# TensorE order in the expert-block loop: the down projection is issued in two halves around the transpose of the next block's tokens

A Trainium2 kernel in raw Bass, reviewed for correctness before it was run.

## The reference

~~~python
import jax, jax.numpy as jnp
from jax import lax
import numpy as np
D_MODEL = 1024
BATCH = 1
SEQ = 512
DEPTH = 1
DEC_BATCH = 8
DEC_SEQ = 1
PAST_LEN = 2048
PAGE_SIZE = 128
HEAD_DIM = 64
MIX_WIDTH = D_MODEL
A_WIDTH = MIX_WIDTH // 2
A_GROUPS = A_WIDTH // HEAD_DIM
CHUNK = 128
B_WIDTH = MIX_WIDTH - A_WIDTH
B_HEADS = B_WIDTH // HEAD_DIM
KV_HEADS = 2
Q_PER_KV = B_HEADS // KV_HEADS
KV_WIDTH = KV_HEADS * HEAD_DIM
WINDOW = 128
IN_WIDTH = 2 * A_WIDTH + B_WIDTH + 2 * KV_WIDTH
N_EXPERTS = 32
TOP_K = 4
D_FF = D_MODEL
SWIGLU_ALPHA = 1.702
SWIGLU_LIMIT = 7.0
PLE_DIM = 256
MOE_BLOCK = 128
EPS = 1e-5
kernel_name = 'hymba_gmlp_swa_sink_moe_ple_step'
def rmsnorm(x, g):
    xf = x.astype(jnp.float32)
    y = xf * lax.rsqrt(jnp.mean(xf * xf, axis=-1, keepdims=True) + EPS)
    return (y * g.astype(jnp.float32)).astype(x.dtype)
def layernorm(x, g, b):
    xf = x.astype(jnp.float32)
    mu = jnp.mean(xf, axis=-1, keepdims=True)
    xc = xf - mu
    y = xc * lax.rsqrt(jnp.mean(xc * xc, axis=-1, keepdims=True) + EPS)
    return (y * g.astype(jnp.float32) + b.astype(jnp.float32)).astype(x.dtype)
def alibi_slopes(n):
    return jnp.exp2(-8.0 * jnp.arange(1, n + 1, dtype=jnp.float32) / n)
def causal_spatial_weights(w_sp):
    mask = jnp.tril(jnp.ones((CHUNK, CHUNK), dtype=bool))
    return jnp.where(mask, w_sp, jnp.zeros_like(w_sp))
def chunk_mlp_prompt(u, v, w_sp, b_sp):
    b_, s_, _ = u.shape
    nc = s_ // CHUNK
    vc = v.reshape(b_, nc, CHUNK, A_GROUPS, HEAD_DIM)
    w = causal_spatial_weights(w_sp)
    mixed = jnp.einsum('gts,bcsgd->bctgd', w, vc) + b_sp.T[None, None, :, :, None]
    return u * mixed.reshape(b_, s_, A_WIDTH)
def chunk_mlp_sample(u, v, w_sp, b_sp):
    b_, n, _ = u.shape
    w = causal_spatial_weights(w_sp)[:, :n, :n]
    vg = v.reshape(b_, n, A_GROUPS, HEAD_DIM)
    mixed = jnp.einsum('gts,bsgd->btgd', w, vg) + b_sp[:, :n].T[None, :, :, None]
    return u * mixed.reshape(b_, n, A_WIDTH)
def sink_attention(q, k, v, dist, valid, sinks):
    b_, c_, lq = q.shape[:3]
    qg = q.reshape(b_, c_, lq, KV_HEADS, Q_PER_KV, HEAD_DIM)
    s = jnp.einsum('bcqkgd,bcskd->bckgqs', qg, k).astype(jnp.float32) * (HEAD_DIM ** -0.5)
    slopes = alibi_slopes(B_HEADS).reshape(KV_HEADS, Q_PER_KV, 1, 1)
    s = s - slopes * dist.astype(jnp.float32)[None, :, None, None]
    s = jnp.where(valid[None, :, None, None], s, jnp.finfo(jnp.float32).min)
    sink = jnp.broadcast_to(sinks.astype(jnp.float32).reshape(KV_HEADS, Q_PER_KV, 1, 1), s.shape[:-1] + (1,))
    p = jax.nn.softmax(jnp.concatenate([s, sink], axis=-1), axis=-1)[..., :-1]
    out = jnp.einsum('bckgqs,bcskd->bcqkgd', p.astype(v.dtype), v)
    return out.reshape(b_, c_, lq, B_WIDTH)
def swa_prompt(q, k, v, sinks):
    b_, s_ = q.shape[:2]
    nb = s_ // WINDOW
    qb = q.reshape(b_, nb, WINDOW, B_HEADS, HEAD_DIM)
    def with_prev(xs):
        xb = xs.reshape(b_, nb, WINDOW, KV_HEADS, HEAD_DIM)
        prev = jnp.pad(xb[:, :-1], ((0, 0), (1, 0), (0, 0), (0, 0), (0, 0)))
        return jnp.concatenate([prev, xb], axis=2)
    i = jnp.arange(WINDOW)[:, None]
    j = jnp.arange(2 * WINDOW)[None, :]
    dist = i + WINDOW - j
    blk = jnp.arange(nb)[:, None, None]
    valid = (dist >= 0) & (dist < WINDOW) & ((blk > 0) | (j >= WINDOW))
    out = sink_attention(qb, with_prev(k), with_prev(v), dist[None], valid, sinks)
    return out.reshape(b_, s_, B_WIDTH)
def swa_sample(q, k_new, v_new, cache_k, cache_v, sinks):
    w = cache_k.shape[1]
    n = q.shape[1]
    keys = jnp.concatenate([cache_k.astype(k_new.dtype), k_new], axis=1)
    vals = jnp.concatenate([cache_v.astype(v_new.dtype), v_new], axis=1)
    i = jnp.arange(n)[:, None]
    j = jnp.arange(w + n)[None, :]
    dist = i + w - j
    valid = (dist >= 0) & (dist < WINDOW)
    out = sink_attention(q[:, None], keys[:, None], vals[:, None], dist[None], valid[None], sinks)
    return out[:, 0], keys[:, -WINDOW:], vals[:, -WINDOW:]
def clamped_swiglu(hid):
    gate = jnp.minimum(hid[..., :D_FF], SWIGLU_LIMIT)
    up = jnp.clip(hid[..., D_FF:], -SWIGLU_LIMIT, SWIGLU_LIMIT)
    return (up + 1.0) * gate * jax.nn.sigmoid(SWIGLU_ALPHA * gate)
def moe(x, w_router, b_router, w_gu, b_gu, w_dn, b_dn):
    n, d = x.shape
    logits = x.astype(jnp.float32) @ w_router.astype(jnp.float32) + b_router.astype(jnp.float32)
    top_val, top_idx = lax.top_k(logits, TOP_K)
    gates = jax.nn.softmax(top_val, axis=-1)
    nk = n * TOP_K
    flat_e = top_idx.reshape(nk)
    flat_tok = jnp.arange(nk) // TOP_K
    flat_gate = gates.reshape(nk)
    order = jnp.argsort(flat_e)
    sorted_e = flat_e[order]
    counts = jnp.bincount(flat_e, length=N_EXPERTS)
    padded = (counts + MOE_BLOCK - 1) // MOE_BLOCK * MOE_BLOCK
    pad_end = jnp.cumsum(padded)
    pad_start = pad_end - padded
    start = jnp.cumsum(counts) - counts
    dest = pad_start[sorted_e] + jnp.arange(nk) - start[sorted_e]
    n_blocks = (nk + N_EXPERTS * (MOE_BLOCK - 1) + MOE_BLOCK - 1) // MOE_BLOCK
    n_rows = n_blocks * MOE_BLOCK
    row_tok = jnp.full((n_rows,), n, dtype=jnp.int32).at[dest].set(flat_tok[order].astype(jnp.int32))
    row_gate = jnp.zeros((n_rows,), x.dtype).at[dest].set(flat_gate[order].astype(x.dtype))
    block_e = jnp.minimum(jnp.searchsorted(pad_end, jnp.arange(n_blocks) * MOE_BLOCK, side='right'), N_EXPERTS - 1)
    x_pad = jnp.concatenate([x, jnp.zeros((1, d), x.dtype)], axis=0)
    xs = x_pad[row_tok].reshape(n_blocks, MOE_BLOCK, d)
    def expert_block(args):
        xb, e = args
        hid = xb @ w_gu[e] + b_gu[e]
        return clamped_swiglu(hid) @ w_dn[e] + b_dn[e]
    ys = lax.map(expert_block, (xs, block_e)).reshape(n_rows, d)
    out = jnp.zeros((n + 1, d), x.dtype).at[row_tok].add(ys * row_gate[:, None])
    return out[:n]
def layer_forward(h, ple, cache_k, cache_v, g_mix, w_in, ln_v_g, ln_v_b, w_sp, b_sp, sinks,
                  g_out_a, g_out_b, w_o, g_moe, w_router, b_router, w_gu, b_gu, w_dn, b_dn,
                  g_ple, w_ple_gate, w_ple_proj):
    b_, s_, _ = h.shape
    z = rmsnorm(h, g_mix) @ w_in
    u = jax.nn.gelu(z[..., :A_WIDTH])
    va = layernorm(jax.nn.gelu(z[..., A_WIDTH:2 * A_WIDTH]), ln_v_g, ln_v_b)
    o = 2 * A_WIDTH
    q = z[..., o:o + B_WIDTH].reshape(b_, s_, B_HEADS, HEAD_DIM)
    o = o + B_WIDTH
    k = z[..., o:o + KV_WIDTH].reshape(b_, s_, KV_HEADS, HEAD_DIM)
    vb = z[..., o + KV_WIDTH:].reshape(b_, s_, KV_HEADS, HEAD_DIM)
    if cache_k is None:
        ya = chunk_mlp_prompt(u, va, w_sp, b_sp)
        yb = swa_prompt(q, k, vb, sinks)
        new_k, new_v = k[:, -WINDOW:], vb[:, -WINDOW:]
    else:
        ya = chunk_mlp_sample(u, va, w_sp, b_sp)
        yb, new_k, new_v = swa_sample(q, k, vb, cache_k, cache_v, sinks)
    mix = jnp.concatenate([rmsnorm(ya, g_out_a), rmsnorm(yb, g_out_b)], axis=-1) @ w_o
    h = h + mix
    h = h + moe(rmsnorm(h, g_moe).reshape(b_ * s_, D_MODEL), w_router, b_router,
                w_gu, b_gu, w_dn, b_dn).reshape(b_, s_, D_MODEL)
    gate = jax.nn.sigmoid(rmsnorm(h, g_ple) @ w_ple_gate)
    h = h + gate * (ple.astype(h.dtype) @ w_ple_proj)
    return h, new_k, new_v, va
def setup_inputs(seed: int = 0) -> dict:
    key = jax.random.key(seed)
    ks = iter(jax.random.split(key, 32))
    def nrm(shape, scale):
        return scale * jax.random.normal(next(ks), shape, jnp.float32)
    L = DEPTH
    w = min(WINDOW, PAST_LEN)
    return {
        'x_prompt': nrm((BATCH, SEQ, D_MODEL), 1.0),
        'x_sample': nrm((DEC_BATCH, DEC_SEQ, D_MODEL), 1.0),
        'cache_swa_k': nrm((L, DEC_BATCH, w, KV_HEADS, HEAD_DIM), 1.0),
        'cache_swa_v': nrm((L, DEC_BATCH, w, KV_HEADS, HEAD_DIM), 1.0),
        'p_prompt': nrm((L, BATCH, SEQ, PLE_DIM), 1.0),
        'p_sample': nrm((L, DEC_BATCH, DEC_SEQ, PLE_DIM), 1.0),
        'g_mix': 1.0 + nrm((L, D_MODEL), 0.05),
        'w_in': nrm((L, D_MODEL, IN_WIDTH), D_MODEL ** -0.5),
        'ln_v_g': 1.0 + nrm((L, A_WIDTH), 0.05),
        'ln_v_b': nrm((L, A_WIDTH), 0.02),
        'w_sp': nrm((L, A_GROUPS, CHUNK, CHUNK), CHUNK ** -0.5),
        'b_sp': 1.0 + nrm((L, A_GROUPS, CHUNK), 0.05),
        'sinks': nrm((L, B_HEADS), 0.5),
        'g_out_a': 1.0 + nrm((L, A_WIDTH), 0.05),
        'g_out_b': 1.0 + nrm((L, B_WIDTH), 0.05),
        'w_o': nrm((L, MIX_WIDTH, D_MODEL), MIX_WIDTH ** -0.5),
        'g_moe': 1.0 + nrm((L, D_MODEL), 0.05),
        'w_router': nrm((L, D_MODEL, N_EXPERTS), D_MODEL ** -0.5),
        'b_router': nrm((L, N_EXPERTS), 0.01),
        'w_gu': nrm((L, N_EXPERTS, D_MODEL, 2 * D_FF), D_MODEL ** -0.5),
        'b_gu': nrm((L, N_EXPERTS, 2 * D_FF), 0.02),
        'w_dn': nrm((L, N_EXPERTS, D_FF, D_MODEL), D_FF ** -0.5),
        'b_dn': nrm((L, N_EXPERTS, D_MODEL), 0.02),
        'g_ple': 1.0 + nrm((L, D_MODEL), 0.05),
        'w_ple_gate': nrm((L, D_MODEL, D_MODEL), D_MODEL ** -0.5),
        'w_ple_proj': nrm((L, PLE_DIM, D_MODEL), PLE_DIM ** -0.5),
        'g_final': 1.0 + nrm((D_MODEL,), 0.05),
    }
def reference(x_prompt, x_sample, cache_swa_k, cache_swa_v, p_prompt, p_sample,
              g_mix, w_in, ln_v_g, ln_v_b, w_sp, b_sp, sinks, g_out_a, g_out_b, w_o,
              g_moe, w_router, b_router, w_gu, b_gu, w_dn, b_dn,
              g_ple, w_ple_gate, w_ple_proj, g_final):
    hp = x_prompt
    hs = x_sample
    pk, pv, sk, sv, scv = [], [], [], [], []
    for l in range(DEPTH):
        lw = (g_mix[l], w_in[l], ln_v_g[l], ln_v_b[l], w_sp[l], b_sp[l], sinks[l],
              g_out_a[l], g_out_b[l], w_o[l], g_moe[l], w_router[l], b_router[l],
              w_gu[l], b_gu[l], w_dn[l], b_dn[l], g_ple[l], w_ple_gate[l], w_ple_proj[l])
        hp, k_p, v_p, _ = layer_forward(hp, p_prompt[l], None, None, *lw)
        hs, k_s, v_s, va_s = layer_forward(hs, p_sample[l], cache_swa_k[l], cache_swa_v[l], *lw)
        pk.append(k_p)
        pv.append(v_p)
        sk.append(k_s)
        sv.append(v_s)
        scv.append(va_s)
    y_prompt = rmsnorm(hp, g_final)
    y_sample = rmsnorm(hs, g_final)
    return (y_prompt, y_sample, jnp.stack(pk), jnp.stack(pv), jnp.stack(sk), jnp.stack(sv), jnp.stack(scv))
_drawn_inputs = setup_inputs
def setup_inputs(seed=0):
    import zlib
    import numpy as np
    out = dict(_drawn_inputs(seed))
    spreads = {}
    factors = {'ln_v_b': 2.88, 'b_gu': 6.982, 'b_dn': 8.0, 'g_ple': 8.0}
    for name, (base, spread) in spreads.items():
        noise = np.random.default_rng([zlib.crc32(name.encode()), seed]).standard_normal(out[name].shape)
        drawn = base * np.exp(spread * noise) if base else spread * noise
        out[name] = __import__('jax').numpy.asarray(drawn.astype(out[name].dtype))
    for name, factor in factors.items():
        out[name] = (out[name] * factor).astype(out[name].dtype)
    return out
~~~

## The kernel before

This version passed the check below.

Parts that the change does not touch are left out, as marked.

~~~python
import math
from contextlib import ExitStack
import concourse.bass as bass
from concourse import mybir
F32 = mybir.dt.float32
F32R = mybir.dt.float32r
I32 = mybir.dt.int32
U32 = mybir.dt.uint32
ALU = mybir.AluOpType
ACT = mybir.ActivationFunctionType
AX = mybir.AxisListType.X
P = 128
EPS = 1e-5
NEG = -3.4028235e38
ALPHA = 1.702
LIMIT = 7.0
GATE_MAX = LIMIT / (1.0 + math.exp(-ALPHA * LIMIT))
class Signals:
    def __init__(self, engine, step):
        self.engine, self.step = engine, step
        self.count, self.grows, self.turn, self.last = {}, {}, 0, None
    def __call__(self, instruction, sem=None):
# ... lines 23 to 46 left out
def hybrid_layer(nc, x_prompt, x_sample, cache_k, cache_v, p_prompt, p_sample, g_mix, w_in, ln_v_g,
# ... lines 48 to 50 left out
    SEQ, D = x_prompt.shape[1:]
    NS = x_sample.shape[0]
    NT = SEQ // P
    TILES = NT + 1
    ROWS = [P] * NT + [NS]
    TOK = SEQ + NS
    KC = D // P
    HALFK = KC // 2
    G, CH = w_sp.shape[1:3]
    HD = cache_k.shape[-1]
    KV = cache_k.shape[3]
    AW = G * HD
    H = sinks.shape[1]
    HG = H // KV
    BW = H * HD
    KVW = KV * HD
    E = w_router.shape[2]
    TOPK = 4
    PLE = w_ple_proj.shape[1]
    PC = PLE // P
    CB = 512
    OVER = TOPK * TOK // (P + 1)
    NBMAX = E + OVER
    TABLE = (NBMAX + 2) * P
    NOWHERE = 1 << 20
    assert CH == P and AW == CB and BW == CB and D == 2 * CB and KC == 8 and TOK * TOPK < NOWHERE
    SLOPES = [2.0 ** (-8.0 * (h + 1) / H) for h in range(H)]
    LEAD = 3
    TILE_B = KC * CB * 4
    HALF_B = TILE_B // 2
    RAW = -(-nc.sbuf_base // 64) * 64
    SPLIT = RAW + 6 * TILE_B
    MAIN = SPLIT + 2 * LEAD * HALF_B
    SIDE = RAW + 4 * TILE_B
    XT_B = KC * TOK * 4
# ... lines 86 to 96 left out
    END = keep + 640 + TILES * E * 4
    assert END <= nc.sbuf_usable_end, (END, nc.sbuf_usable_end)
    ctx = ExitStack()
    def sem(name):
        return ctx.enter_context(nc.semaphore(name))
    def dram(name, shape, dt):
        return nc.dram_tensor(name, shape, dt, kind="Internal").ap()
# ... lines 104 to 108 left out
    bank = ctx.enter_context(nc.psum_tensor("bank", [P, 8, 512], F32))
# ... lines 110 to 122 left out
    IN_COLS = [CB, CB, CB, 2 * KVW]
# ... lines 124 to 149 left out
    NQ = 4
# ... lines 151 to 166 left out
    PAIRS = 4
    LOOP = SPLIT + 2 * PAIRS * HALF_B
# ... lines 169 to 181 left out
    def write_lo(dve, n, s, h, cols, hi_sem, lo_sem, wait_used, landed_value):
# ... lines 183 to 186 left out
        nc.vector.tensor_tensor(half_lo[n % LEAD][:, :, 0:cols], raw_half(s, h, cols),
                                half_hi[n % LEAD][:, :, 0:cols].bitcast(F32), ALU.subtract).then_inc(lo_sem, 1)
    def used_after(first, done):
        def wait_used(engine, n):
            if n % 2 == 0:
                engine.wait_ge(first, n // 2 + 1)
            else:
                engine.wait_ge(done, TILES * (n // 2 + 1))
        return wait_used
    NZ = 2 * len(IN_COLS)
# ... lines 197 to 201 left out
    with nc.Block() as block:
# ... lines 203 to 267 left out
        def _(act):
            mine = act_steps.on(act)
            act.dma_start(gain[:], g_mix[0:1, :].to_broadcast([P, D])).then_inc(gain_landed, 16)
            for t in range(TILES):
                R = ROWS[t]
# ... lines 273 to 323 left out
        def _(dve):
            mine = dve_steps.on(dve)
            dve.wait_ge(gain_landed, 16)
            for t in range(TILES):
                R = ROWS[t]
# ... lines 329 to 355 left out
            for t in range(TILES):
                R = ROWS[t]
# ... lines 358 to 374 left out
        def _(pe):
            pe.wait_ge(ident_ready, 1)
            for t in range(TILES):
                R = ROWS[t]
# ... lines 379 to 430 left out
    UNITS = [(n, g) for n in range(NT) for g in range(KV)]
# ... lines 432 to 439 left out
    S_SCORED, S_SCORES_TURNED, S_PROBS_TURNED, S_SUMMED, S_TURNED = 1, 2, 3, 4, 5
    S_EXP, S_PROBS_READY, S_SUMS_CUT, S_Y_READY = 1, 2, 3, 4
    S_CUT, S_MAX, S_PROB = 1, 2, 3
# ... lines 443 to 478 left out
    with nc.Block() as block:
# ... lines 480 to 631 left out
        def _(pe):
# ... lines 633 to 666 left out
            def turn(u):
                n, g = UNITS[u]
                pe.wait_ge(exp_ready, u + 1)
                if u >= 1:
                    pe.wait_ge(pT_ready, u)
                js = (1,) if n == 0 else (0, 1)
                for i in range(HG):
                    for jj, j in enumerate(js):
                        x = i * len(js) + jj
                        last = nc.tensor.transpose(bank[:, 4 + x // 4, (x % 4) * P:(x % 4 + 1) * P],
                                                   probs[u % 2][:, i, j * P:(j + 1) * P], ident[:])
                last.then_inc(pT_banked, 1)
            def values(u):
                n, g = UNITS[u]
                pe.wait_ge(pT_ready, u + 1)
                if u >= 2:
                    pe.wait_ge(pv_read, u - 1)
                js = (1,) if n == 0 else (0, 1)
                for i in range(HG):
                    for jj, j in enumerate(js):
                        last = nc.tensor.matmul(o_bank(u)[:, i, :], pT[:, i * len(js) + jj, :],
                                                v_nat[:, n - 1 + j, g * HD:(g + 1) * HD],
                                                start=jj == 0, stop=j == 1)
# ... lines 690 to 767 left out
    LATE = MAIN + 2 * XT_B + TILES * 2 * CB * 4 + 2 * D * 4 + 512
# ... lines 769 to 786 left out
    def turned_h(act, t):
        R = ROWS[t]
# ... lines 789 to 795 left out
    def choose(dve, mine, t):
        R = ROWS[t]
# ... lines 798 to 815 left out
    def place(dve, mine, t):
        R = ROWS[t]
# ... lines 818 to 829 left out
    with nc.Block() as block:
# ... lines 831 to 887 left out
        def _(act):
# ... lines 889 to 901 left out
            for t in range(TILES):
                R = ROWS[t]
# ... lines 904 to 918 left out
        def _(dve):
# ... lines 920 to 932 left out
            for w in range(2):
# ... lines 934 to 939 left out
                for t in range(TILES):
                    R = ROWS[t]
# ... lines 942 to 950 left out
            for t in range(TILES):
                R = ROWS[t]
# ... lines 953 to 1021 left out
        def _(pe):
# ... lines 1023 to 1037 left out
            for t in range(TILES):
                R = ROWS[t]
# ... lines 1040 to 1063 left out
            def turn_h(t):
                R = ROWS[t]
# ... lines 1066 to 1075 left out
            for t in range(TILES):
                R = ROWS[t]
# ... lines 1078 to 1108 left out
    xg_turned, xg_hi_ready, xg_lo_ready = sem("xg_turned"), sem("xg_hi_ready"), sem("xg_lo_ready")
    acts_turned, aT_hi_ready, aT_lo_ready = sem("acts_turned"), sem("aT_hi_ready"), sem("aT_lo_ready")
    gate_ready, up_read, acts_ready, y_ready = sem("gate_ready"), sem("up_read"), sem("acts_ready"), sem("y_ready")
    def piece(b, k):
        return k if isinstance(b, int) and b == 0 else 12 * b - 4 + k
    def pair(b, k):
        return k % PAIRS if isinstance(b, int) and b == 0 else (k - 4) % PAIRS
    def landed(b, k):
        return 16 * (b + 1)
    def blocks(engine):
        return engine.value_load(n_extra[0:1, 0:1], min_val=0, max_val=OVER) + E
    def expert_of(engine, b):
        return b if isinstance(b, int) else engine.value_load(block_expert[0:1, bass.ds(b, 1)], min_val=0, max_val=E - 1)
    def gate_up_rows(e, c):
        return w_gu_v[e, :, c, :]
    def down_rows(e, j):
        return w_dn_v[e, :, 2 * j:2 * j + 2, :]
    with nc.Block() as block:
        @block.sync
        def _(sp):
            def gate_up(b):
                e = expert_of(sp, b)
                for c in range(8):
                    sp.wait_ge(hi_ready, piece(b - 1, c) + 1)
                    sp.wait_ge(lo_ready, piece(b - 1, c) + 1)
                    sp.dma_start(w_slot[c][:], gate_up_rows(e, c)).then_inc(w_landed[c], 16)
            def down(b):
                e = expert_of(sp, b)
                for j in range(4):
# ... lines 1138 to 1143 left out
            with sp.Fori(2, nb) as b:
                gate_up(b)
                down(b - 1)
            for s in range(3):
                sp.wait_ge(hi_ready, piece(nb - 1, 2 * s + 1) + 1)
# ... lines 1149 to 1151 left out
                else:
                    sp.dma_start(raw[2][:].rearrange("p c n -> p (c n)")[:, 0:PC * D].rearrange("p (c n) -> p c n", c=PC),
                                 w_pp_v).then_inc(raw_landed[2], 16)
            down(nb - 1)
        @block.gpsimd
        def _(pool):
            nb = blocks(pool)
            last_token, last_row = pool.to_reg(TOK - 1), pool.to_reg(TOPK * TOK - 1)
            def fetch(b):
                pool.dma_start(idx_in[:], slot_table[b * P:(b + 1) * P, :] if isinstance(b, int)
                               else slot_table[bass.ds(b * P, P), :]).then_inc(idx_in_landed, 16)
                pool.wait_ge(idx_in_landed, 16 * (b + 1))
                if not isinstance(b, int) or b >= 1:
                    pool.wait_ge(xg_turned, b)
                pool.sem_inc(indices_seen, 1)
                pool.indirect_dma_start(xg[:], None, hn_rows, bass.IndirectOffsetOnAxis(idx_in[:, 0:1], 0),
                                        bounds_check=last_token, oob_is_err=False).then_inc(xg_landed, 16)
                pool.wait_ge(xg_landed, 16 * (b + 1))
            def bias(b):
                e = expert_of(pool, b)
                if not isinstance(b, int) or b >= 1:
                    pool.wait_ge(half_used, piece(b - 1, 0) + 1)
                pool.dma_start(bias_sb[0:2, :].rearrange("s (q n) -> s q n", q=NQ).bitcast(F32),
                               bias_rows[:, :, e, :]).then_inc(bias_landed, 16)
            def store(b):
                pool.dma_start(idx_out[:], slot_table[bass.ds(b * P, P), :] if not isinstance(b, int)
                               else slot_table[b * P:(b + 1) * P, :]).then_inc(idx_out_landed, 16)
                pool.wait_ge(idx_out_landed, 16 * (b + 1))
                pool.wait_ge(y_ready, b + 1)
                pool.sem_inc(indices_seen, 1)
                pool.indirect_dma_start(expert_rows, bass.IndirectOffsetOnAxis(idx_out[:, 1:2], 0), y_sb[:], None,
                                        bounds_check=last_row, oob_is_err=False).then_inc(y_stored, 16)
                pool.wait_ge(y_stored, 16 * (b + 1))
            pool.wait_ge(ones_ready, 1)
            bias(0)
            pool.wait_ge(xg_clear, 1)
            fetch(0)
            fetch(1)
            bias(1)
            fetch(2)
            bias(2)
            fetch(3)
            store(0)
            with pool.Fori(2, nb) as b:
                bias(b + 1)
                fetch(b + 2)
                store(b - 1)
            store(nb - 1)
        @block.scalar
        def _(act):
            nb = blocks(act)
            def hi(b, k, down=0):
                act.wait_ge(w_landed[k + down], landed(b, k + down))
                if not isinstance(b, int) or piece(b, k) >= PAIRS:
                    act.wait_ge(half_used, piece(b, k) - PAIRS + 1)
                nc.scalar.activation(pair_hi[pair(b, k)][:], w_slot[k + down][:], ACT.Copy).then_inc(hi_ready, 1)
            def x_hi(b):
                act.wait_ge(xg_turned, b + 1)
                for j in range(2):
                    last = nc.scalar.activation(xg_hi[:, 4 * j:4 * j + 4, :], bank[:, 6 + j, :], ACT.Copy)
                last.then_inc(xg_hi_ready, 1)
            def a_hi(b):
                act.wait_ge(acts_turned, b + 1)
                for p in range(2):
                    nc.scalar.activation(aT_hi[:, 4 * p:4 * p + 4, :], bank[:, 6 + p, :], ACT.Copy).then_inc(aT_hi_ready, 1)
            def gate(b):
                act.wait_ge(half_used, piece(b, 7) + 1)
                if not isinstance(b, int) or b >= 1:
                    act.wait_ge(acts_ready, 2 * b)
                for p in range(2):
                    nc.scalar.activation(gate_sb[:, p * CB:(p + 1) * CB], bank[:, p, :], ACT.Gelu_apprx_sigmoid).then_inc(gate_ready, 1)
            def y_out(b, done):
                act.wait_ge(half_used, done)
                if not isinstance(b, int) or b >= 1:
                    act.wait_ge(y_stored, 16 * b)
                for s in range(2):
                    last = nc.scalar.activation(y_sb[:, s * CB:(s + 1) * CB], bank[:, 4 + s, :], ACT.Copy)
                last.then_inc(y_ready, 1)
            def turn(b, down):
                if down:
                    a_hi(b - 1)
                for k in range(PAIRS, 8):
                    hi(b, k)
                if down:
                    for k in range(8, 11):
                        hi(b, k)
                gate(b)
                if down:
                    hi(b, 11)
                x_hi(b + 1)
            def ahead(b):
                for k in range(PAIRS):
                    hi(b, k)
            ahead(0)
            x_hi(0)
            turn(0, False)
            ahead(1)
            turn(1, True)
            with act.Fori(2, nb) as b:
                ahead(b)
                y_out(b - 2, piece(b - 1, 11) + 1)
                turn(b, True)
            hi(nb, 0, 8)
            hi(nb, 1, 8)
            hi(nb, 2, 8)
            hi(nb, 3, 8)
            y_out(nb - 2, piece(nb - 1, 11) + 1)
            a_hi(nb - 1)
            y_out(nb - 1, piece(nb, 3) + 1)
        @block.vector
        def _(dve):
            mine = Signals(dve, e_dve)
            nb = blocks(dve)
            def lo(b, k, down=0):
                dve.wait_ge(hi_ready, piece(b, k) + 1)
                mine(nc.vector.tensor_tensor(pair_lo[pair(b, k)][:], w_slot[k + down][:],
                                             pair_hi[pair(b, k)][:].bitcast(F32), ALU.subtract), lo_ready)
            def x_lo(b):
                dve.wait_ge(xg_hi_ready, b + 1)
                for j in range(2):
                    last = nc.vector.tensor_tensor(xg_lo[:, 4 * j:4 * j + 4, :], bank[:, 6 + j, :],
                                                   xg_hi[:, 4 * j:4 * j + 4, :].bitcast(F32), ALU.subtract)
                mine(last, xg_lo_ready)
            def a_lo(b):
                for p in range(2):
                    dve.wait_ge(aT_hi_ready, 2 * b + p + 1)
                    last = nc.vector.tensor_tensor(aT_lo[:, 4 * p:4 * p + 4, :], bank[:, 6 + p, :],
                                                   aT_hi[:, 4 * p:4 * p + 4, :].bitcast(F32), ALU.subtract)
                mine(last, aT_lo_ready)
            def clamp(b):
                dve.wait_ge(half_used, piece(b, 7) + 1)
                for p in range(2):
                    mine(nc.vector.tensor_scalar(up_sb[:, p * CB:(p + 1) * CB], bank[:, 2 + p, :], 1.0 - LIMIT, 1.0 + LIMIT,
                                                 ALU.max, ALU.min), up_read)
            def activate(b):
                if not isinstance(b, int) or b >= 1:
                    dve.wait_ge(acts_turned, b)
                for p in range(2):
                    dve.wait_ge(gate_ready, 2 * b + p + 1)
                    dve.wait_ge(up_read, 2 * b + p + 1)
                    cols = slice(p * CB, (p + 1) * CB)
                    mine(nc.vector.scalar_tensor_tensor(acts[:, cols], gate_sb[:, cols], GATE_MAX, up_sb[:, cols],
                                                        ALU.min, ALU.mult), acts_ready)
            def turn(b, down):
                if down:
                    a_lo(b - 1)
                for k in range(PAIRS, 8):
                    lo(b, k)
                if down:
                    for k in range(8, 11):
                        lo(b, k)
                clamp(b)
                activate(b)
                if down:
                    lo(b, 11)
                x_lo(b + 1)
            def ahead(b):
                for k in range(PAIRS):
                    lo(b, k)
            mine(nc.vector.memset(xg[:], 0.0), xg_clear)
            mine(nc.vector.memset(bias_sb[:].bitcast(F32), 0.0))
            mine(nc.vector.memset(ones_r[:].bitcast(F32), 1.0), ones_ready)
            ahead(0)
            x_lo(0)
            turn(0, False)
            ahead(1)
            turn(1, True)
            with dve.Fori(2, nb) as b:
                ahead(b)
                turn(b, True)
            lo(nb, 0, 8)
            lo(nb, 1, 8)
            lo(nb, 2, 8)
            lo(nb, 3, 8)
            a_lo(nb - 1)
        @block.tensor
        def _(pe):
            nb = blocks(pe)
            def turn_x(b):
                pe.wait_ge(xg_landed, 16 * (b + 1))
                if not isinstance(b, int) or b >= 2:
                    pe.wait_ge(aT_hi_ready, 2 * (b - 1))
                    pe.wait_ge(aT_lo_ready, b - 1)
                for c in range(KC):
                    last = nc.tensor.transpose(bank[:, 6 + c // 4, (c % 4) * P:(c % 4 + 1) * P],
                                               xg[:, c * P:(c + 1) * P], ident[:])
                last.then_inc(xg_turned, 1)
            def turn_acts(b):
                pe.wait_ge(xg_hi_ready, b + 2)
                pe.wait_ge(xg_lo_ready, b + 2)
                for p in range(2):
                    pe.wait_ge(acts_ready, 2 * b + p + 1)
                    for c in range(4):
                        last = nc.tensor.transpose(bank[:, 6 + p, c * P:(c + 1) * P],
                                                   acts[:, p * CB + c * P:p * CB + (c + 1) * P], ident[:])
                last.then_inc(acts_turned, 1)
            def gate_up(b):
                if not isinstance(b, int) or b >= 1:
                    pe.wait_ge(gate_ready, 2 * b)
                    pe.wait_ge(up_read, 2 * b)
                pe.wait_ge(bias_landed, 16 * (b + 1))
                for n in range(4):
                    nc.tensor.matmul(bank[:, n, :], ones_r[:], bias_sb[:, n * CB:(n + 1) * CB], start=True, stop=False)
                pe.wait_ge(xg_hi_ready, b + 1)
                pe.wait_ge(xg_lo_ready, b + 1)
                for c in range(KC):
                    w_hi, w_lo = pair_hi[pair(b, c)], pair_lo[pair(b, c)]
                    pe.wait_ge(hi_ready, piece(b, c) + 1)
                    for x in (xg_hi, xg_lo):
                        for n in range(4):
                            nc.tensor.matmul(bank[:, n, :], x[:, c, :], w_hi[:, n * CB:(n + 1) * CB], start=False, stop=False)
                    pe.wait_ge(lo_ready, piece(b, c) + 1)
                    for n in range(4):
                        last = nc.tensor.matmul(bank[:, n, :], xg_hi[:, c, :], w_lo[:, n * CB:(n + 1) * CB],
                                                start=False, stop=c == KC - 1)
                    last.then_inc(half_used, 1)
            def down(b, first):
                pe.wait_ge(aT_hi_ready, 2 * (b + 1))
                pe.wait_ge(aT_lo_ready, b + 1)
                if not isinstance(b, int) or b >= 1:
                    pe.wait_ge(y_ready, b)
                for j in range(4):
                    k = first + j
                    w_hi, w_lo = pair_hi[pair(b + 1, k)], pair_lo[pair(b + 1, k)]
                    pe.wait_ge(hi_ready, piece(b + 1, k) + 1)
                    for a in (aT_hi, aT_lo):
                        for i in range(2):
                            for s in range(2):
                                nc.tensor.matmul(bank[:, 4 + s, :], a[:, 2 * j + i, :], w_hi[:, i * D + s * CB:i * D + (s + 1) * CB],
                                                 start=j == 0 and i == 0 and a is aT_hi, stop=False)
                    pe.wait_ge(lo_ready, piece(b + 1, k) + 1)
                    for i in range(2):
                        for s in range(2):
                            last = nc.tensor.matmul(bank[:, 4 + s, :], aT_hi[:, 2 * j + i, :],
                                                    w_lo[:, i * D + s * CB:i * D + (s + 1) * CB],
                                                    start=False, stop=j == 3 and i == 1)
                    last.then_inc(half_used, 1)
            pe.wait_ge(ones_ready, 1)
            turn_x(0)
            gate_up(0)
            turn_x(1)
            turn_acts(0)
            gate_up(1)
            turn_x(2)
            down(0, 8)
            turn_acts(1)
            with pe.Fori(2, nb) as b:
                gate_up(b)
                turn_x(b + 1)
                down(b - 1, 8)
                turn_acts(b)
            down(nb - 1, 0)
    o = RAW + 2 * TILE_B + PC * D * 4
    pT_hi = [scratch(f"pT_hi_{i}", [P, PC, P], F32R) for i in range(2)]
    pT_lo = [scratch(f"pT_lo_{i}", [P, PC, P], F32R) for i in range(2)]
    assert o <= RAW + 3 * TILE_B
    o = RAW + 3 * TILE_B
    wg_hi = scratch("wg_hi", [P, KC, D], F32R)
    wg_lo = scratch("wg_lo", [P, KC, D], F32R)
    wp_hi = scratch("wp_hi", [P, PC, D], F32R)
    wp_lo = scratch("wp_lo", [P, PC, D], F32R)
    gain_p = scratch("gain_p", [P, D])
    gain_f = scratch("gain_f", [P, D])
    b_down = scratch("b_down", [E, D])
    ple_in = [scratch(f"ple_in_{i}", [P, PLE]) for i in range(2)]
    gT = scratch("gT", [E, P])
    f_stat = scratch("f_stat", [P, 8 * TILES])
    assert o <= MAIN
    o = MAIN
    HB = 3
    y_in = [scratch(f"y_in_{i}", [P, TOPK, D]) for i in range(2)]
    h_in = [scratch(f"h_in_{i}", [P, D]) for i in range(HB)]
    f_norm = scratch("f_norm", [P, D])
    sg = scratch("sg", [P, D])
    fT_hi = scratch("fT_hi", [P, KC, P], F32R)
    fT_lo = scratch("fT_lo", [P, KC, P], F32R)
    assert o <= keep, o - keep
    b_down_landed = sem("b_down_landed")
    h_in_landed, y_in_landed, ple_landed = ([sem(f"h_in_landed_{i}") for i in range(HB)],
        [sem(f"y_in_landed_{i}") for i in range(2)], [sem(f"ple_landed_{i}") for i in range(2)])
    y_first_landed = sem("y_first_landed")
    wg_hi_ready, wg_lo_ready = sem("wg_hi_ready"), sem("wg_lo_ready")
    turned_in, turned_read, pT_lo_ready, bdn_done = sem("turned_in"), sem("turned_read"), sem("pT_lo_ready"), sem("bdn_done")
    moe_ready, f_ss, f_normed, fT_banked, fT_hi_ready, fT_lo_ready = (sem(n) for n in (
        "moe_ready", "f_ss", "f_normed", "fT_banked", "fT_hi_ready", "fT_lo_ready"))
    ple_gate_done, ple_proj_done, sg_ready, out_ready, out_ss, y_final, out_stored, embedding_read = (sem(n) for n in (
        "ple_gate_done", "ple_proj_done", "sg_ready", "out_ready", "out_ss", "y_final", "out_stored", "embedding_read"))
    y_by_token = expert_rows.rearrange("(k t) n -> t k n", k=TOPK)
    y_p, y_s = y_prompt[0], y_sample[:, 0, :]
    raw_pp = raw[2][:].rearrange("p c n -> p (c n)")[:, 0:PC * D].rearrange("p (c n) -> p c n", c=PC)
    def two_banks(b, R):
        return bank[0:R, b:b + 2, :].rearrange("p b n -> p (b n)")
    with nc.Block() as block:
        @block.sync
        def _(sp):
            for t in range(TILES):
                R = ROWS[t]
                if t >= 2:
                    sp.wait_ge(turned_in, t - 1)
                sp.dma_start(ple_in[t % 2][0:R, :], tokens(p_prompt[0, 0], p_sample[0, :, 0, :], t)).then_inc(ple_landed[t % 2], 16)
                if t == 0:
                    sp.dma_start(b_down[:], b_dn[0]).then_inc(b_down_landed, 16)
                    sp.dma_start(h_in[0][:], rows_of(h_rows, 0)).then_inc(h_in_landed[0], 16)
                    sp.dma_start(y_in[0][:, 0:2, :], y_by_token[0:R, 0:2, :]).then_inc(y_first_landed, 16)
                    sp.dma_start(y_in[0][:, 2:TOPK, :], y_by_token[0:R, 2:TOPK, :]).then_inc(y_in_landed[0], 16)
                    sp.dma_start(gain_p[:], g_ple[0:1, :].to_broadcast([P, D])).then_inc(gain_landed, 16)
                    sp.dma_start(gain_f[:], g_final.rearrange("(o d) -> o d", o=1).to_broadcast([P, D])).then_inc(gain_landed, 16)
                    continue
                if t >= 2:
                    sp.wait_ge(moe_ready, t - 1)
                sp.dma_start(y_in[t % 2][0:R], rows_of(y_by_token, t)).then_inc(y_in_landed[t % 2], 16)
                if t >= HB:
                    sp.wait_ge(out_stored, 16 * (t - HB + 1))
                sp.dma_start(h_in[t % HB][0:R, :], rows_of(h_rows, t)).then_inc(h_in_landed[t % HB], 16)
        @block.gpsimd
        def _(pool):
            for t in range(TILES):
                pool.wait_ge(y_final, t + 1)
                pool.dma_start(tokens(y_p, y_s, t), h_in[t % HB][0:ROWS[t], :]).then_inc(out_stored, 16)
            pool.wait_ge(out_stored, 16 * TILES)
        @block.scalar
        def _(act):
            mine = act_steps.on(act)
            nb = blocks(act)
            def inputs(t):
                R = ROWS[t]
                act.wait_ge(turned_in, t + 1)
                if t >= 1:
                    act.wait_ge(bdn_done, t)
                if t >= 2:
                    act.wait_ge(ple_proj_done, t - 1)
                nc.scalar.activation(gT[:, 0:R], bank[0:E, 0, 0:R], ACT.Copy)
                nc.scalar.activation(pT_hi[t % 2][:, :, 0:R], bank[:, 1, 0:PC * R].rearrange("p (c r) -> p c r", c=PC),
                                     ACT.Copy).then_inc(turned_read, 1)
            def norm_in(t):
                R = ROWS[t]
                act.wait_ge(moe_ready, t + 1)
                st = f_stat[0:R, 8 * t:8 * t + 8]
                if t >= 1:
                    act.wait_ge(fT_banked, t)
                mine(nc.scalar.activation(f_norm[0:R, :], h_in[t % HB][0:R, :], ACT.Square, accum_out=st[:, 0:1]))
                mine.settle()
                mine(nc.scalar.activation(st[:, 0:1], st[:, 0:1], ACT.Sqrt, scale=1.0 / D, bias=EPS), f_ss)
            def norm_out(t):
                R = ROWS[t]
                st = f_stat[0:R, 8 * t:8 * t + 8]
                act.wait_ge(out_ready, t + 1)
                mine(nc.scalar.activation(sg[0:R, :], h_in[t % HB][0:R, :], ACT.Square, accum_out=st[:, 2:3]))
                mine.settle()
                mine(nc.scalar.activation(st[:, 2:3], st[:, 2:3], ACT.Sqrt, scale=1.0 / D, bias=EPS), out_ss)
            act.wait_ge(raw_landed[2], 32)
            nc.scalar.activation(wp_hi[:], raw_pp, ACT.Copy).then_inc(wg_hi_ready, 1)
            inputs(0)
            for w in range(2):
                act.wait_ge(raw_landed[w], 48)
                nc.scalar.activation(wg_hi[:, :, w * CB:(w + 1) * CB], raw[w][:], ACT.Copy).then_inc(wg_hi_ready, 1)
            norm_in(0)
            for t in range(TILES):
                R = ROWS[t]
                act.wait_ge(fT_banked, t + 1)
                for j in range(2):
                    last = nc.scalar.activation(fT_hi[:, 4 * j:4 * j + 4, 0:R],
                                                bank[:, 2 + j, 0:4 * R].rearrange("p (c r) -> p c r", c=4), ACT.Copy)
                last.then_inc(fT_hi_ready, 1)
                if t + 1 < TILES:
                    inputs(t + 1)
                if t >= 1:
                    norm_out(t - 1)
                if t + 1 < TILES:
                    norm_in(t + 1)
                act.wait_ge(ple_gate_done, t + 1)
                if t >= 1:
                    mine.settle()
                mine(nc.scalar.activation(sg[0:R, :], two_banks(4, R), ACT.Sigmoid), sg_ready)
            norm_out(TILES - 1)
        @block.vector
        def _(dve):
            mine = dve_steps.on(dve)
            def inputs(t):
                R = ROWS[t]
                dve.wait_ge(turned_read, t + 1)
                if t >= 2:
                    dve.wait_ge(ple_proj_done, t - 1)
                mine(nc.vector.tensor_tensor(pT_lo[t % 2][:, :, 0:R], bank[:, 1, 0:PC * R].rearrange("p (c r) -> p c r", c=PC),
                                             pT_hi[t % 2][:, :, 0:R].bitcast(F32), ALU.subtract), pT_lo_ready)
            def add_experts(t):
                R = ROWS[t]
                h = h_in[t % HB][0:R, :]
                dve.wait_ge(h_in_landed[t % HB], 16 * (t // HB + 1))
                dve.wait_ge(bdn_done, t + 1)
                mine(nc.vector.tensor_tensor(h, h, two_banks(0, R), ALU.add))
                for k in range(TOPK):
                    if k == 0 and t == 0:
                        dve.wait_ge(y_first_landed, 16)
                    elif k == 0 or (k == 2 and t == 0):
                        dve.wait_ge(y_in_landed[t % 2], 16 * (t // 2 + 1))
                    mine.settle()
                    mine(nc.vector.scalar_tensor_tensor(h, y_in[t % 2][0:R, k, :], gates[0:R, t, k:k + 1], h, ALU.mult, ALU.add),
                         moe_ready if k == TOPK - 1 else None)
            def norm_in(t):
                R = ROWS[t]
                h, st = h_in[t % HB][0:R, :], f_stat[0:R, 8 * t:8 * t + 8]
                dve.wait_ge(f_ss, t + 1)
                mine(nc.vector.reciprocal(st[:, 1:2], st[:, 0:1]))
                mine.settle()
                mine(nc.vector.scalar_tensor_tensor(f_norm[0:R, :], h, st[:, 1:2], gain_p[0:R, :], ALU.mult, ALU.mult), f_normed)
            def gate_embedding(t):
                R = ROWS[t]
                dve.wait_ge(sg_ready, t + 1)
                dve.wait_ge(ple_proj_done, t + 1)
                mine(nc.vector.tensor_tensor(sg[0:R, :], sg[0:R, :], two_banks(6, R), ALU.mult), embedding_read)
            def add_embedding(t):
                R = ROWS[t]
                h = h_in[t % HB][0:R, :]
                dve.wait_ge(embedding_read, t + 1)
                mine(nc.vector.tensor_tensor(h, h, sg[0:R, :], ALU.add), out_ready)
            def norm_out(t):
                R = ROWS[t]
                h, st = h_in[t % HB][0:R, :], f_stat[0:R, 8 * t:8 * t + 8]
                dve.wait_ge(out_ss, t + 1)
                mine(nc.vector.reciprocal(st[:, 3:4], st[:, 2:3]))
                mine.settle()
                mine(nc.vector.scalar_tensor_tensor(h, h, st[:, 3:4], gain_f[0:R, :], ALU.mult, ALU.mult), y_final)
            def split_gate(w):
                dve.wait_ge(wg_hi_ready, w + 2)
                mine(nc.vector.tensor_tensor(wg_lo[:, :, w * CB:(w + 1) * CB], raw[w][:],
                                             wg_hi[:, :, w * CB:(w + 1) * CB].bitcast(F32), ALU.subtract), wg_lo_ready)
            dve.wait_ge(wg_hi_ready, 1)
            mine(nc.vector.tensor_tensor(wp_lo[:], raw_pp, wp_hi[:].bitcast(F32), ALU.subtract), wg_lo_ready)
            inputs(0)
            add_experts(0)
            split_gate(0)
            dve.wait_ge(gain_landed, 96)
            norm_in(0)
            for t in range(TILES):
                R = ROWS[t]
                if t >= 1:
                    gate_embedding(t - 1)
                dve.wait_ge(fT_banked, t + 1)
                dve.wait_ge(fT_hi_ready, t + 1)
                for j in range(2):
                    last = nc.vector.tensor_tensor(fT_lo[:, 4 * j:4 * j + 4, 0:R],
                                                   bank[:, 2 + j, 0:4 * R].rearrange("p (c r) -> p c r", c=4),
                                                   fT_hi[:, 4 * j:4 * j + 4, 0:R].bitcast(F32), ALU.subtract)
                mine(last, fT_lo_ready)
                if t + 1 < TILES:
                    inputs(t + 1)
                if t == 0:
                    split_gate(1)
                else:
# ... lines 1602 to 1612 left out
        def _(pe):
            def turn_inputs(t):
                R = ROWS[t]
# ... lines 1616 to 1641 left out
            for t in range(TILES):
                R = ROWS[t]
# ... lines 1644 to 1667 left out
_INS = ['x_prompt', 'x_sample', 'cache_swa_k', 'cache_swa_v', 'p_prompt', 'p_sample', 'g_mix', 'w_in', 'ln_v_g',
        'ln_v_b', 'w_sp', 'b_sp', 'sinks', 'g_out_a', 'g_out_b', 'w_o', 'g_moe', 'w_router', 'b_router', 'w_gu',
        'b_gu', 'w_dn', 'b_dn', 'g_ple', 'w_ple_gate', 'w_ple_proj', 'g_final']
def kernel(**inputs):
# ... lines 1672 to 1677 left out
    for name in _INS:
        a = _np.ascontiguousarray(inputs[name])
        arrays[f"in_{name}"] = a
        args.append(nc.dram_tensor(f"in_{name}", a.shape, _mybir.dt.from_np(a.dtype), kind="ExternalInput").ap())
    L, B, S, D = inputs['p_prompt'].shape[0], *inputs['x_prompt'].shape
    _, DB, W, KV, HD = inputs['cache_swa_k'].shape
    DS = inputs['x_sample'].shape[1]
    A = inputs['ln_v_g'].shape[1]
    shapes = [(B, S, D), (DB, DS, D), (L, B, W, KV, HD), (L, B, W, KV, HD), (L, DB, W, KV, HD), (L, DB, W, KV, HD),
              (L, DB, DS, A)]
    for i, shape in enumerate(shapes):
        args.append(nc.dram_tensor(f"out_{i}", shape, _mybir.dt.float32, kind="ExternalOutput").ap())
# ... lines 1690 to 1693 left out
~~~

## The change

The change is meant to give the gather of the next block's tokens more time to land before TensorE needs it. The first two weight pieces of the previous block's down projection now run directly after `gate_up`, then `turn_x` transposes the next tokens, and the last two pieces follow. `down` takes a `js` range, so the waits for the activations and the output banks come only with piece 0, while the PSUM accumulation in banks 4 and 5 continues across both calls.

~~~diff
--- before.py
+++ after.py
@@ -1364,14 +1364,15 @@
                     for n in range(4):
                         last = nc.tensor.matmul(bank[:, n, :], xg_hi[:, c, :], w_lo[:, n * CB:(n + 1) * CB],
                                                 start=False, stop=c == KC - 1)
                     last.then_inc(half_used, 1)
-            def down(b, first):
-                pe.wait_ge(aT_hi_ready, 2 * (b + 1))
-                pe.wait_ge(aT_lo_ready, b + 1)
-                if not isinstance(b, int) or b >= 1:
-                    pe.wait_ge(y_ready, b)
-                for j in range(4):
+            def down(b, first, js=range(4)):
+                if 0 in js:
+                    pe.wait_ge(aT_hi_ready, 2 * (b + 1))
+                    pe.wait_ge(aT_lo_ready, b + 1)
+                    if not isinstance(b, int) or b >= 1:
+                        pe.wait_ge(y_ready, b)
+                for j in js:
                     k = first + j
                     w_hi, w_lo = pair_hi[pair(b + 1, k)], pair_lo[pair(b + 1, k)]
                     pe.wait_ge(hi_ready, piece(b + 1, k) + 1)
                     for a in (aT_hi, aT_lo):
@@ -1391,15 +1392,17 @@
             gate_up(0)
             turn_x(1)
             turn_acts(0)
             gate_up(1)
+            down(0, 8, range(2))
             turn_x(2)
-            down(0, 8)
+            down(0, 8, range(2, 4))
             turn_acts(1)
             with pe.Fori(2, nb) as b:
                 gate_up(b)
+                down(b - 1, 8, range(2))
                 turn_x(b + 1)
-                down(b - 1, 8)
+                down(b - 1, 8, range(2, 4))
                 turn_acts(b)
             down(nb - 1, 0)
     o = RAW + 2 * TILE_B + PC * D * 4
     pT_hi = [scratch(f"pT_hi_{i}", [P, PC, P], F32R) for i in range(2)]
~~~

## The check

The check is the build for the chip, then a run in the instruction-level simulator with its race detector on. The run must end, and the outputs must be finite and agree with the reference within bounds. The ways it can end:

A. it passes
B. a data race: two accesses to the same memory (SBUF, PSUM or DRAM) that nothing orders, a PSUM bank conflict among them
C. a semaphore race: a wait that different increments can meet, or an increment or clear that is not ordered with a wait and can change what the wait sees
D. deadlock or hang: instructions wait on each other for ever, whether the build finds the cycle, the simulator stops, or the run times out
E. NaN or inf turns up in an output or on the way
F. wrong values: finite, but they differ from the reference by more than the check allows
G. a read of memory that was never written or still holds another tile's data, or an access out of bounds
H. the build refuses the kernel: no space, an operand or instruction that the hardware rules do not allow, or a check of the builder such as low-precision accumulation
I. the chip stops the program with an error

## The review, before the run

Only the TensorE stream of the expert block changes. ACT, DVE, Pool and SP keep their order, so the questions are whether the new order can wait in a circle and whether any engine relied on the old one.

**Deadlock, steady trip b.**
- PE now runs `gate_up(b)`, pieces 8 and 9, `turn_x(b+1)`, pieces 10 and 11, `turn_acts(b)`.
- Pieces 8 and 9 need `hi_ready` and `lo_ready` up to `piece(b, 9) + 1`. ACT issues `hi(b, 8..10)` before `gate(b)` and well before `x_hi(b + 1)`. Those wait for `half_used` from `gate_up` columns 4 to 6, which PE has already issued.
- DVE issues `lo(b, 8..10)` before `clamp(b)`.
- Piece 11 needs `hi(b, 11)`, which ACT issues before `x_hi(b + 1)`. It also needs `lo(b, 11)`, which follows `activate(b)`. That waits for `gate_ready` and `acts_turned >= b`, both available without `turn_x(b+1)`.
- The `y_ready >= b-1` wait now stands ahead of `turn_x(b+1)`. It needs `y_out(b-2)`, which ACT runs before `turn(b)`. That needs `store(b-3)`, which Pool reaches after `fetch(b)`, and `fetch(b)` needs only `turn_x(b-1)`. There is no cycle.
- `turn_x(b+1)` needs `fetch(b+1)`, which Pool issues in trip b-1 once `xg_turned >= b+1`, from `turn_x(b)`.

**Deadlock, first trips.**
- `down(0, 8, range(2))` has no `y_ready` wait. `a_hi(0)` opens ACT's `turn(1, True)` and needs only `turn_acts(0)`.
- `fetch(3)` then needs `turn_x(2)`, which follows the first half with nothing behind it.
- At b=2, `down(1)` needs `y_ready >= 1` from `y_out(0)`. That waits for `half_used` 20, reached at the end of the prologue's `down(0)`.

**Counts.** `turn_x` does not touch `half_used`, so its sequence is unchanged: eight from `gate_up`, then four from `down`, with `piece(1, 8) = 16` up to `piece(1, 11) = 19`. `xg_turned` still rises once per block, and `acts_turned` still follows all four pieces.

**Orderings other engines might have inherited.** `half_used` at `piece(b, 8)` or `piece(b, 9)` no longer implies that `turn_x(b+1)` is done. ACT uses those values in `ahead(b+1)`, after its own `xg_turned` wait in `x_hi(b+1)`. Pool's `bias` uses only piece 0. Apart from its last call, `y_out` uses piece 11, which still follows `turn_x`.

**PSUM banks 4 and 5.** `start=j==0 and i==0 and a is aT_hi` fires only in the first call, and `stop=j == 3 and i == 1` only in the second. The transposes between them write banks 6 and 7. The Trainium skill's PSUM page limits a `first_mm` clear to the 2 KiB bank written, so the open partial sums keep their bits. Nothing reads banks 4 and 5 before `y_out` sees the piece 11 count. The previous read is closed by `pe.wait_ge(y_ready, b)` ahead of piece 0.

**PSUM banks 6 and 7.** `turn_x(b+1)` still waits `aT_hi_ready >= 2b` and `aT_lo_ready >= b`, so ACT and DVE have finished with the old activations. `turn_acts(b)` still waits `xg_hi_ready` and `xg_lo_ready` at `b + 2`.

**SBUF reuse.**
- `aT_hi` and `aT_lo` are rewritten after `acts_turned`, which TensorE's program order puts behind the second half.
- `xg_hi` and `xg_lo` are rewritten after `xg_turned`, still behind `gate_up(b)`.
- The pair buffers are released piece by piece through `half_used`, as before.
- The second half skips the `aT` waits, but PE passed them in the first half.

**Shapes, build and numerics.** `js` is a Python range, so `0 in js` is decided at build time even when `b` is symbolic. The final `down(nb - 1, 0)` uses the default `range(4)` and keeps its waits. The matmuls into banks 4 and 5 have the same operands and order, so the sums are unchanged.

The place that deserves the least trust is the `y_ready` wait ahead of `turn_x`, because it puts ACT and Pool progress in front of the next gather. The chain above closes it.

A 95%, B 1%, C 0.5%, D 2%, E 0.3%, F 0.5%, G 0.2%, H 0.4%, I 0.1%
Forecast: A

## The result

The version passed the check. It also gave the right result on a Trainium2 chip.

## Which parts matter

Each of these was run through the same check:

- the change without its part at lines 1395 to 1396 (from `turn_x(2)`) of the kernel before: passed the check
- the change without its part at lines 1400 to 1401 (from `turn_x(b + 1)`) of the kernel before: passed the check

## Why

The change alters only the order in which TensorE issues its work. The things to check are that every wait still has a holder that can move, that splitting `down` leaves the sums and the counts alone, and that no other engine relied on the old order; the review covers the last point.

**The wait now ahead of `turn_x`.** In the loop, `down(b - 1, 8, range(2))` stands before `turn_x(b + 1)`, so `pe.wait_ge(y_ready, b)`, with `b` there the block number of the call, now holds back the transpose.
- In trip b the target is b - 1, which `y_out(b-2)` supplies. ACT issues that after `ahead(b)` and before `turn(b, True)`.
- `ahead(b)` needs `half_used` up to 12b - 4, the end of the previous trip's `down`. `y_out(b-2)` needs that same count.
- `y_out(b-2)` also needs `store(b-3)`. Pool reaches that after `fetch(b)`, and `fetch(b)` needs `xg_turned` at b, given by `turn_x(b-1)`.

Nothing in this chain needs `turn_x(b+1)`, which lies behind the waiter.

**The weight pieces.** Piece k of trip b has number 12b - 4 + k. `hi(b, 8)` waits for the release of piece `(b, 4)`, and `hi(b, 11)` for the release of `(b, 7)`. Both releases come from `gate_up(b)`, which stands first on TensorE. ACT issues `hi(b, 11)` before `x_hi(b + 1)`, and DVE issues `lo(b, 11)` before `x_lo(b + 1)`. All four pieces can therefore be ready without the new transpose.

**The open sum in banks 4 and 5.** `start=j==0 and i==0 and a is aT_hi` is keyed to the real `j`, so only the first call starts a sum. `stop=j == 3 and i == 1` fires only in the second. The transposes in between write `bank[:, 6 + c // 4, ...]`. By the Trainium skill's PSUM page, a clear reaches only the bank that is written.

**Banks 6 and 7.** `turn_x` keeps its own waits on `aT_hi_ready` and `aT_lo_ready`. `turn_acts(b)` keeps `pe.wait_ge(xg_hi_ready, b + 2)` and its `lo` twin.

**Small slips that would have broken it** (none of them run):
- Putting the first half before `gate_up(b)`. TensorE would wait for `hi(b, 8)`, which waits for a `half_used` increment from the `gate_up(b)` behind it: a deadlock.
- Putting `turn_x(b + 1)` after `turn_acts(b)`. The wait in `turn_acts` needs `x_hi(b + 1)`, which needs the transpose behind it: a deadlock.
- Keying `start` to the first matmul of each call. On a chip the second call would drop the sums of pieces 8 and 9: finite, wrong values.

The `if 0 in js` guard is not such a place. Repeating those waits in the second call would meet counts already reached.

**What the runs decide.** The full change passed. It also passed with the prologue's reordering left out, and with the loop's reordering left out. Neither new order needs the other: the prologue and the loop hand over the same counts whichever order each one uses.

**What they do not settle.** No time was printed, so whether the gather gains slack is not shown. Most of `Signals`, through which DVE makes its increments in this block, is left out above.

## On a chip

The version also gave the right result on a Trainium2 chip, so the simulator pass does not stand alone here. One correct run does not cover every timing of gathers and engines; that rests on the semaphore waits in the code. The open sum in banks 4 and 5 rests on the skill page on PSUM, which gives the clear as the written bank and its quadrants.

## The review in hindsight

The forecast was right. The deciding step was following the wait that had moved: "The `y_ready >= b-1` wait now stands ahead of `turn_x(b+1)`", carried through `y_out(b-2)`, `store(b-3)` and `fetch(b)` to `turn_x(b-1)`, which is already done. The second was seeing that `half_used` at pieces 8 and 9 no longer implies the transpose, and finding that ACT has its own `xg_turned` wait.

One link was passed over. Pieces 8 to 11 also need their weights to land: `hi` begins with `act.wait_ge(w_landed[k + down], landed(b, k + down))`, and the review says only that SP keeps its order. The visible part closes some of it, since SP's `gate_up(b)`, which stands ahead of SP's `down(b - 1)`, waits on `hi_ready` and `lo_ready` of block b - 1. The loop body of SP's `down` is left out.

## What to carry to other kernels

When work on one in-order engine is reordered, list the waits that now stand ahead of something they used to follow, and trace each back to an instruction already issued. Check also what other engines inferred from a count that now arrives earlier. When an accumulation is split over two calls, make sure that the start and stop flags follow the position in the whole sum, and that work in between writes other PSUM banks.
